# A change to a kernel

A Trainium2 kernel in Tile. Each change is traced through the code before it is run; then its result is given, and at the end why.

## The inputs

From the reference program:

~~~python
D_MODEL = 1024
BATCH = 1
SEQ = 256
DEPTH = 2
N_HEADS = 16
HEAD_DIM = D_MODEL // N_HEADS
Q_BLOCK = 128
MOBA_BLOCK = 256
MOBA_TOPK = 3
N_BUCKETS = 32
MAX_DISTANCE = 128
D_FF = 2816
N_EXPERTS = 8
TOP_K = 2
D_FF_EXPERT = 3584
N_DENSE = (DEPTH + 1) // 2
N_MOE = DEPTH // 2
RMS_EPS = 1e-6
NEG_BIG = -1e30
kernel_name = 'hybrid_stickbreak_moba_moe_block'
_drawn_inputs = setup_inputs
def setup_inputs(seed: int = 0) -> dict:
    key = jax.random.key(seed)
    ks = jax.random.split(key, 14)
    nrm = lambda k, shape, fan_in: jax.random.normal(k, shape, jnp.float32) * fan_in ** -0.5
    x = jax.random.normal(ks[0], (BATCH, SEQ, D_MODEL), jnp.float32)
    w_qkv = nrm(ks[1], (DEPTH, D_MODEL, 3 * D_MODEL), D_MODEL)
    w_o = nrm(ks[2], (DEPTH, D_MODEL, D_MODEL), D_MODEL)
    mixer_norm = 1.0 + 0.02 * jax.random.normal(ks[3], (DEPTH, D_MODEL), jnp.float32)
    ffn_norm = 1.0 + 0.02 * jax.random.normal(ks[4], (DEPTH, D_MODEL), jnp.float32)
    rel_bias = 0.5 * jax.random.normal(ks[5], (N_BUCKETS, N_HEADS), jnp.float32)
    w1 = nrm(ks[6], (N_DENSE, D_MODEL, D_FF), D_MODEL)
    w3 = nrm(ks[7], (N_DENSE, D_MODEL, D_FF), D_MODEL)
    w2 = nrm(ks[8], (N_DENSE, D_FF, D_MODEL), D_FF)
    router = nrm(ks[9], (N_MOE, D_MODEL, N_EXPERTS), D_MODEL)
    e_w1 = nrm(ks[10], (N_MOE, N_EXPERTS, D_MODEL, D_FF_EXPERT), D_MODEL)
    e_w3 = nrm(ks[11], (N_MOE, N_EXPERTS, D_MODEL, D_FF_EXPERT), D_MODEL)
    e_w2 = nrm(ks[12], (N_MOE, N_EXPERTS, D_FF_EXPERT, D_MODEL), D_FF_EXPERT)
    final_norm = 1.0 + 0.02 * jax.random.normal(ks[13], (D_MODEL,), jnp.float32)
    return {'x': x, 'w_qkv': w_qkv, 'w_o': w_o, 'mixer_norm': mixer_norm,
            'ffn_norm': ffn_norm, 'rel_bias': rel_bias, 'w1': w1, 'w3': w3, 'w2': w2,
            'router': router, 'e_w1': e_w1, 'e_w3': e_w3, 'e_w2': e_w2,
            'final_norm': final_norm}
def setup_inputs(seed=0):
    import zlib
    import numpy as np
    out = dict(_drawn_inputs(seed))
    spreads = {}
    factors = {}
    for name, (base, spread) in spreads.items():
        noise = np.random.default_rng([zlib.crc32(name.encode()), seed]).standard_normal(out[name].shape)
        drawn = base * np.exp(spread * noise) if base else spread * noise
        out[name] = __import__('jax').numpy.asarray(drawn.astype(out[name].dtype))
    for name, factor in factors.items():
        out[name] = (out[name] * factor).astype(out[name].dtype)
    return out
~~~

## The kernel

This version passes the check below. Parts that the changes do not touch are left out, as marked.

~~~python
# ... lines 1 to 3 stand in the diff
import concourse.tile as tile
from concourse import mybir
from concourse.bass import ds
from concourse._compat import with_exitstack
F32 = mybir.dt.float32
F32R = mybir.dt.float32r
BF16 = mybir.dt.bfloat16
AF = mybir.ActivationFunctionType
ALU = mybir.AluOpType
PSUM = bass.MemoryType.PSUM
P = 128
D = 1024
S = 256
NB = S // P
NC = D // P
NH = 16
DH = 64
DFF = 2816
NE = 8
DFE = 3584
FC = 512
EPS = 1e-6
BIG = 1e30
# ... lines 27 to 36 stand in the diff
    nc = tc.nc
    nc.scalar.preload_act_table_set("natural_log_exp_and_others")
    const = ctx.enter_context(tc.tile_pool(name="const", bufs=1))
    ring = ctx.enter_context(tc.tile_pool(name="ring", bufs=RING))
    split = ctx.enter_context(tc.tile_pool(name="split", bufs=4))
    act = ctx.enter_context(tc.tile_pool(name="act", bufs=1))
    small = ctx.enter_context(tc.tile_pool(name="small", bufs=2))
    psp = ctx.enter_context(tc.tile_pool(name="psp", bufs=1, space=PSUM))
    dramp = ctx.enter_context(tc.tile_pool(name="dramp", bufs=1, space=bass.MemoryType.DRAM))
    bank = [psp.tile([P, FC], F32, name=f"bank{i}") for i in range(8)]
    jobs = []
    def cols(w, f0, fn, nk=4):
        v = w.rearrange("(c p) f -> p c f", p=P)
        for c in range(0, NC, nk):
            jobs.append((v[:, c:c + nk, f0:f0 + fn], nk, fn))
    def rows(w, f0, fn):
        v = w[f0:f0 + fn].rearrange("(p j) d -> p j d", p=P)
        for j in range(0, fn // P, 2):
            jobs.append((v[:, j:j + 2], 2, D))
    def orows(w, r0, n=FC):
        v = w[r0:r0 + n].rearrange("(c p) d -> p c d", p=P)
        for j in range(0, n // P, 2):
            jobs.append((v[:, j:j + 2], 2, D))
    fcs = [(0, DFF % FC)] + [(f, FC) for f in range(DFF % FC, DFF, FC)]
    ecs = [(f, min(FC, DFE - f)) for f in range(0, DFE, FC)]
    for layer in range(2):
# ... lines 63 to 65 left out
        for g in range(2):
            orows(w_o[layer], g * 512)
        if layer == 0:
            for i, (f0, fn) in enumerate(fcs):
                cols(w1[0], f0, fn, 4 if fn == FC else 8)
                cols(w3[0], f0, fn, 4 if fn == FC else 8)
# ... lines 72 to 75 left out
    for e in range(NE):
        for f0, fn in ecs:
            cols(e_w1[0, e], f0, fn)
            cols(e_w3[0, e], f0, fn)
            if prev is not None:
                rows(e_w2[0, prev[0]], prev[1], prev[2])
            prev = (e, f0, fn)
    tail = e_w2[0, prev[0]][prev[1]:].rearrange("(p j) d -> p j d", p=P)
    jobs.append((tail[:, :, :FC], 4, FC))
    jobs.append((tail[:, :2, FC:], 2, FC))
    jobs.append((tail[:, 2:, FC:], 2, FC))
    def behind(*pairs):
        for a, b in pairs:
            if b is not None:
                tc.add_manual_dep(a.ins, b.ins.name,
# ... lines 91 to 117 stand in the diff
            k = min(nk, HALF // fn)
            for c0 in range(0, nk, k):
                wh = split.tile([P, HALF], F32R, name="wh")
                wl = split.tile([P, HALF], F32R, name="wl")
                m = k * fn
                src = t[:, c0 * fn:c0 * fn + m]
                if g is None:
                    i0 = nc.scalar.activation(wh[:, :m], src, AF.Copy)
                    i1 = nc.vector.tensor_sub(wl[:, :m], src, wh[:, :m].bitcast(F32))
                    if taken >= free:
                        behind((i0, hold[0]), (i1, hold[1]))
                else:
                    for c in range(k):
                        cs = slice(c * fn, (c + 1) * fn)
                        gc = gcol[:, g, got + c0 + c:got + c0 + c + 1]
                        i0 = nc.scalar.activation(wh[:, cs], src[:, cs], AF.Copy, scale=gc)
                        i1 = nc.vector.scalar_tensor_tensor(
                            wl[:, cs], src[:, cs], gc, wh[:, cs].bitcast(F32), op0=ALU.mult,
# ... lines 136 to 141 stand in the diff
            got += nk
        assert got == n
    def mm3(ps, s, m, start, stop):
        i0 = nc.tensor.matmul(ps, s[0], m[0], start=start, stop=False)
        nc.tensor.matmul(ps, s[0], m[1], start=False, stop=False)
        i1 = nc.tensor.matmul(ps, s[1], m[0], start=False, stop=stop)
        return i0, i1
    def split_out(src, h, l):
# ... lines 150 to 174 stand in the diff
                            pattern=[[1, P]], channel_multiplier=-1)
    iota = const.tile([P, P], BF16, name="iota")
    nc.gpsimd.iota(iota, pattern=[[1, P]], base=1, channel_multiplier=0,
                   allow_small_or_imprecise_dtypes=True)
    before = const.tile([P, NE, NE], BF16, name="before")
    nc.gpsimd.memset(before, 1.0)
    nc.gpsimd.affine_select(out=before, in_=before, compare_op=ALU.is_gt, fill=0.0, base=0,
                            pattern=[[1, NE], [-1, NE]], channel_multiplier=0)
    rv_d = dramp.tile([NH, P, NV], F32, name="rv_d")
    rb = op0.tile([N_BUCKETS, NH], F32, name="rb", bufs=1)
# ... lines 185 to 194 stand in the diff
                      ap=[[NV - 1, P], [P * NV, n], [1, S]])
# ... lines 196 to 225 stand in the diff
    def rms_row(pool, n, ps):
        for b in range(NB):
            nc.tensor.matmul(ps[:, b * P:(b + 1) * P], rms[n][b].to_broadcast([P, P]), ident,
                             start=b == 0, stop=b == NB - 1, skip_group_check=True)
        t = pool.tile([P, S], F32, name="rms_row", bufs=1)
        nc.scalar.activation(t, ps[:, :S], AF.Copy)
        return t
    def turned(ps, c, w):
        for m in range(4):
            to = ps[m // 2].rearrange("p (m b t) -> p m b t", b=NB, t=P)[:, m % 2]
            ms = slice(m * P, (m + 1) * P)
            for i, (a, z) in enumerate(((0, x_h), (0, x_l), (1, x_h))):
                nc.tensor.matmul(to, w[a][:, ms], z[:, :, c], start=c + i + m % 2 == 0,
                                 stop=c == NC - 1 and m % 2 == 1 and i == 2,
# ... lines 240 to 247 stand in the diff
        acc = [[bank[0], bank[1]], [bank[2], bank[7]]]
        qT, kT, vv = {}, {}, {}
        if not layer:
            identb = wp.tile([P, P], BF16, name="identb", bufs=1)
            nc.vector.tensor_copy(identb, ident)
            maskb = wp.tile([P, P], BF16, name="maskb", bufs=1)
# ... lines 254 to 256 left out
            tri = wp.tile([P, P], F32, name="tri", bufs=1)
            nc.gpsimd.memset(tri, -1.0)
            nc.gpsimd.affine_select(out=tri, in_=tri, compare_op=ALU.is_ge, fill=0.0, base=0,
                                    pattern=[[-1, P]], channel_multiplier=1)
            ntri = wp.tile([P, P], F32R, name="ntri", bufs=1)
            nc.vector.tensor_copy(ntri, tri)
            nones = wp.tile([P, P], F32R, name="nones", bufs=1)
# ... lines 264 to 273 stand in the diff
                for c, w in enumerate(stream(NC, layer)):
                    yield from turned(ps, c, w)
                for i in range(2):
                    nc.vector.scalar_tensor_tensor(
                        t[:, 2 * i:2 * i + 2], ps[i].rearrange("p (m t) -> p m t", t=S),
                        qs if part == 0 else 1.0,
                        row.unsqueeze(1).to_broadcast([P, 2, S]), op0=ALU.mult, op1=ALU.mult)
# ... lines 281 to 286 stand in the diff
            else:
                for c, w in enumerate(stream(NC, layer)):
                    for b in range(NB):
                        mm3(ps[b], xs(b, c), w, c == 0, c == NC - 1)
                        yield
            if part == 2:
                nc.scalar.activation(t[:, 0], ps[0], AF.Copy, scale=rs[0])
                nc.vector.tensor_scalar(t[:, 1], ps[1], rs[1], None, op0=ALU.mult)
                return
            nat = [op.tile([P, FC], F32, name="nat") for _ in range(NB)]
            nc.scalar.activation(nat[0], ps[0], AF.Copy, scale=rs[0])
            nc.vector.tensor_scalar(nat[1], ps[1], rs[1], None, op0=ALU.mult)
            for b in range(NB):
                for i in range(4):
                    nc.tensor.transpose(bank[2][:, i * P:(i + 1) * P],
                                        nat[b][:, i * P:(i + 1) * P], ident)
                nc.vector.tensor_scalar(t[:, :, b * P:(b + 1) * P],
                                        bank[2].rearrange("p (i t) -> p i t", t=P), qs, None,
                                        op0=ALU.mult)
        rot = [0]
        def next_bank(n):
            if not layer:
# ... lines 309 to 327 left out
        def stick(n):
# ... lines 329 to 332 left out
            nc.tensor.matmul(z[:, S:], k[:, P:], q[:, P:], start=False, stop=False,
                             skip_group_check=True)
            nc.tensor.matmul(z[:, :P], identb, maskb, start=False, stop=False,
                             skip_group_check=True)
            nc.tensor.matmul(z[:, S:], identb, maskb, start=False, stop=True,
                             skip_group_check=True)
# ... lines 339 to 348 left out
            for i, s in enumerate((sl, sh)):
                nc.tensor.matmul(z, ntri, s, start=False, stop=False, skip_group_check=True)
                nc.tensor.matmul(z[:, P:S], nones, s[:, S:], start=False, stop=i == 1,
                                 skip_group_check=True)
# ... lines 353 to 356 left out
        def soft(n):
# ... lines 358 to 361 left out
            nc.tensor.matmul(z[:, :P], q[:, :P], k[:, :P], start=True, stop=False,
                             skip_group_check=True)
# ... lines 364 to 368 left out
            halves = ((slice(0, P), slice(P, S)), (slice(P, 3 * P), slice(0, S)))
# ... lines 370 to 379 left out
            pt = next_bank(n)[:, :3 * P]
# ... lines 381 to 386 left out
        def w_out(g):
            def part(b, i, w):
                pr = g * 4 + i
                first = None
                for half in range(2):
                    i0, i1 = mm3(acc[b][half],
                        (oh_t[:, pr, b * P:(b + 1) * P], ol_t[:, pr, b * P:(b + 1) * P]),
                        tuple(a[:, half * FC:(half + 1) * FC] for a in w), pr == 0, pr == NC - 1)
                    first = first or i0
                return first, i1
            if g == 0:
                for i, w in enumerate(stream(4)):
                    for b in range(NB):
                        part(b, i, w)
# ... lines 401 to 403 left out
            for i in range(2):
                w = next(ws)
                for b in range(NB):
                    part(b, i, w)
                    yield
            ws = list(ws)
            for b in range(NB):
                for i in range(2):
                    first, final = part(b, i + 2, ws[i])
                if b:
                    behind((first, b0_last))
                b0_last = final
                for half in range(2):
                    hs = slice(half * FC, (half + 1) * FC)
                    nc.vector.tensor_add(ht[b][:, hs], ht[b][:, hs], acc[b][half])
                then(b)
        def chain(*gens):
            for x in gens:
                yield from x()
# ... lines 423 to 429 stand in the diff
        fill1 = w_out(0)
        fill2 = w_out(1)
        def pump(f, n):
            for _ in range(n):
                next(f, None)
        head = soft if layer else stick
        running = {}
# ... lines 437 to 442 stand in the diff
                next(running[s])
            pump(f, n // 2)
            if 0 <= s - 2 < NH:
                next(running[s - 2])
            pump(f, n - n // 2)
            if 0 <= s - 3 < NH:
                next(running.pop(s - 3), None)
        pools.close()
        mid()
        for _ in fill2:
            pass
    def gate_mul(t, p1, p3, n, rs=None):
# ... lines 455 to 457 left out
        else:
            nc.scalar.activation(t[:, :n], p1[:, :n], AF.Silu, scale=rs)
            nc.vector.scalar_tensor_tensor(t[:, :n], p3[:, :n], rs, t[:, :n], op0=ALU.mult,
                                           op1=ALU.mult)
        return t
    def hid_t(t, n, ps, a, c, apart=True):
        k = n // P
        tv = t[:, :n].rearrange("p (f j) -> p j f" if apart else "p (j f) -> p j f", j=k)
        for j in range(k):
            nc.tensor.transpose(ps[:, j * P:(j + 1) * P], tv[:, j], ident)
        split_out(ps[:, :n], a[:, :n], c[:, :n])
        return [(a[:, j * P:(j + 1) * P], c[:, j * P:(j + 1) * P]) for j in range(k)]
    def down(ps, hT, j, w, start, stop):
        for half in range(2):
            mm3(ps[half], hT[j], tuple(a[:, half * FC:(half + 1) * FC] for a in w),
                start and j == 0, stop and j == len(hT) - 1)
    def dense_ffn(pool, hold, then):
        y = [[bank[0], bank[1]], [bank[2], bank[7]]]
        pend = None
        last = len(fcs) - 1
        for i, (f0, n) in enumerate(fcs):
            if i == 0:
# ... lines 480 to 487 left out
                hT = [hid_t(hid[b], n, y[b][0], pool.tile([P, FC], F32R, name="hth"),
                            pool.tile([P, FC], F32R, name="htl"), False) for b in range(NB)]
            else:
# ... lines 491 to 495 left out
                hT = [[], []]
                for m in range(2):
                    u = [pool.tile([P, FC], F32, name="hid") for _ in range(2)]
                    for k in range(2):
                        nc.vector.tensor_mul(u[k].rearrange("p (m t) -> p m t", t=S),
                                             bank[3 + 2 * k + m].rearrange("p (m t) -> p m t", t=S),
# ... lines 502 to 505 left out
                    split_out(u[1], a, z)
                    for j in range(2):
                        for b in range(NB):
                            ts = slice(j * S + b * P, j * S + (b + 1) * P)
                            hT[b].append((a[:, ts], z[:, ts]))
            if pend is not None:
                for j, w in enumerate(stream(len(pend[0]))):
                    for b in range(NB):
                        down(y[b], pend[b], j, w, i == 1, False)
            pend = hT
        ws = list(stream(len(pend[0])))
        for b in range(NB):
            for j, w in enumerate(ws):
                down(y[b], pend[b], j, w, False, True)
            for half in range(2):
# ... lines 521 to 530 stand in the diff
    layer0.close()
    with tc.tile_pool(name="fp", bufs=4) as fp:
        dense_ffn(fp, hold, lambda b: hold.append(norm_t(b, 1)))
    mp = ctx.enter_context(tc.tile_pool(name="mp", bufs=1))
    rt = mp.tile([P, NC, NE], F32, name="rt")
    nc.gpsimd.dma_start(rt, router[0].rearrange("(c p) e -> p c e", p=P))
    nc.vector.tensor_mul(rt, rt, gcol[:, 3].unsqueeze(2).to_broadcast([P, NC, NE]))
    lg = mp.tile([P, NB, NE], F32, name="lg")
# ... lines 539 to 558 stand in the diff
        eq = mp.tile([P, NE, NE], BF16, name="eq")
        nc.vector.tensor_tensor(eq, oth, own, op=ALU.is_equal)
        nc.vector.tensor_mul(eq, eq, before)
# ... lines 562 to 582 stand in the diff
            nc.gpsimd.dma_start(t, src.partition_broadcast(P))
            gains.append(t)
    tiles = {}
    def bias(pool, n):
# ... lines 587 to 607 stand in the diff
    ex = mp.tile([P, 3, NB], F32, name="ex")
    gate = mp.tile([P, NB, NE], F32, name="gate")
    def gates():
        for i in range(2):
            behind((nc.vector.tensor_scalar(isk[:, i], rank, float(i), None, op0=ALU.is_equal),
                    held[1]))
            for b in range(NB):
                nc.vector.scalar_tensor_tensor(top[:, i, b], lg[:, b], rms[3][b], isk[:, i, b],
                                               op0=ALU.mult, op1=ALU.mult)
# ... lines 617 to 619 left out
        nc.vector.tensor_scalar(ex[:, 1], ex[:, 0], 1.0, None, op0=ALU.add)
        nc.vector.reciprocal(ex[:, 1], ex[:, 1])
        nc.vector.tensor_mul(ex[:, 2], ex[:, 0], ex[:, 1])
        for b in range(NB):
            nc.vector.tensor_scalar(gate[:, b], isk[:, 0, b], ex[:, 1, b:b + 1], None,
                                    op0=ALU.mult)
# ... lines 626 to 655 stand in the diff
        for b in range(NB):
            nc.tensor.matmul(ps[:, S:S + 1], pe[:, b].bitcast(F32), gate[:, b, e:e + 1],
# ... lines 658 to 664 stand in the diff
        nc.scalar.activation(yh, y[half], AF.Copy, scale=gs)
# ... lines 666 to 672 stand in the diff
            yh, yl = split_y(half, gs, out)
            for b in range(NB):
                ps = bank[7] if n % 2 else bank[2]
                n += 1
                nc.tensor.matmul(ps, pt[:, b], yl, start=True, stop=False)
                i0 = nc.tensor.matmul(ps, pt[:, b], yh, start=False, stop=True)
# ... lines 679 to 692 stand in the diff
            for bk in (b1, b3):
                if bk == b3:
                    held[:] = None, None
# ... lines 696 to 702 stand in the diff
                    down(y, hT, j, w, pend[0] == 0, pend[0] == len(ecs) - 1)
# ... lines 704 to 710 stand in the diff
                    for b in range(NB):
                        nc.tensor.matmul(cps[:, :NE], ones, sel[:, b], start=b == 0,
                                         stop=b == NB - 1)
                    most = mp.tile([P, 1], F32, name="most")
                    nc.vector.tensor_reduce(most, cps[:, :NE], axis=mybir.AxisListType.X,
                                            op=ALU.max)
# ... lines 717 to 730 stand in the diff
        nc.sync.dma_start(row[half][:1],
                          final_norm[half * FC:(half + 1) * FC].unsqueeze(0))
    most_v = nc.values_load(most_i[0:1, 0:1], min_val=0, max_val=S)
    def rest(e):
        gs = ep.tile([P, 1], F32, name="gs")
        scr = ring.tile([P, GRAN], F32, name="raw")
        scr2 = ring.tile([P, GRAN], F32, name="raw")
        pe = scr2[:, D + S:D + 2 * S].rearrange("p (b t) -> p b t", t=P)
        xe = scr2[:, :D].rearrange("p (c t) -> p c t", t=P)
        pt = scr2[:, D:D + S].rearrange("p (b t) -> p b t", t=P)
        for b in range(NB):
            nc.vector.tensor_scalar(pe[:, b], iota, pos2[:, b, ds(e, 1)], None, op0=ALU.is_equal)
        for b in range(NB):
            nc.tensor.transpose(bank[2][:, b * P:(b + 1) * P], pe[:, b], ident)
        nc.vector.tensor_copy(pt.rearrange("p b t -> p (b t)"), bank[2][:, :S])
        ge = ep.tile([P, NB], F32, name="ge")
# ... lines 747 to 750 left out
        nc.vector.tensor_copy(gs, bank[7][:, :1])
        for i in range(2):
            for c in range(4):
                cc = 4 * i + c
                for b in range(NB):
                    nc.tensor.matmul(bank[3 + i][:, c * P:(c + 1) * P],
                                     hn[b][:, cc * P:(cc + 1) * P], pe[:, b],
                                     start=b == 0 and c == 0, stop=b == NB - 1 and c == 3,
                                     skip_group_check=True)
            nc.vector.tensor_copy(xe[:, 4 * i:4 * i + 4].rearrange("p c t -> p (c t)"),
                                  bank[3 + i])
        for i, (f0, n) in enumerate(ecs):
# ... lines 763 to 765 left out
                    t = ring.tile([P, GRAN], F32, name="raw")
# ... lines 767 to 772 left out
            hT = scr[:, D:D + FC]
            hv = hid.rearrange("p (f j) -> p j f", j=4)
            for j in range(4):
                nc.tensor.transpose(bank[2][:, j * P:(j + 1) * P], hv[:, j], ident)
            nc.vector.tensor_copy(hT, bank[2])
            wv = e_w2[0][ds(e, 1), f0:f0 + n].rearrange("o (p j) d -> p (o j) d", p=P)
            for j in range(0, 4, 2):
                t = ring.tile([P, GRAN], F32, name="raw")
                tv = t.rearrange("p (c f) -> p c f", f=D)
                nc.sync.dma_start(tv, wv[:, j:j + 2])
                for k in range(2):
                    for half in range(2):
                        nc.tensor.matmul(bank[5 + half], hT[:, (j + k) * P:(j + k + 1) * P],
                                         tv[:, k, half * FC:(half + 1) * FC],
                                         start=i == 0 and j + k == 0,
                                         stop=i == len(ecs) - 1 and j + k == 3)
        yf = scr[:, :D]
        for half in range(2):
            hs = slice(half * FC, (half + 1) * FC)
            nc.vector.tensor_scalar(yf[:, hs], bank[5 + half], gs, None, op0=ALU.mult)
            for b in range(NB):
                nc.tensor.matmul(bank[3 + b], pt[:, b], yf[:, hs], start=True, stop=True)
                nc.vector.tensor_add(ht[b][:, hs], ht[b][:, hs], bank[3 + b])
    with tc.If(most_v > P):
        with tc.For_i(0, NE) as e:
            rest(e)
    ss = small.tile([P, NB, 2], F32, name="ss2")
    for half in range(2):
# ... lines 801 to 807 stand in the diff
                                 accum_out=ss[:, b, half:half + 1])
    for b in range(NB):
        behind((nc.vector.tensor_mul(ht[b][:, :FC], ht[b][:, :FC], bank[3]), i1))
        ms = small.tile([P, 1], F32, name="ms")
        nc.vector.tensor_scalar(ms, ss[:, b, 0:1], 1.0 / D, EPS, op0=ALU.mult, op1=ALU.add)
        i1 = nc.vector.scalar_tensor_tensor(ms, ss[:, b, 1:2], 1.0 / D, ms, op0=ALU.mult,
# ... lines 814 to 816 left out
        nc.scalar.activation(hn[b][:, :FC], ht[b][:, :FC], AF.Copy, scale=rs)
        nc.sync.dma_start(out[0, b * P:(b + 1) * P, :FC], hn[b][:, :FC])
        nc.vector.scalar_tensor_tensor(hn[b][:, FC:], ht[b][:, FC:], rs, bank[4],
                                       op0=ALU.mult, op1=ALU.mult)
        nc.sync.dma_start(out[0, b * P:(b + 1) * P, FC:], hn[b][:, FC:])
_INS = ['x', 'w_qkv', 'w_o', 'mixer_norm', 'ffn_norm', 'rel_bias', 'w1', 'w3', 'w2', 'router',
        'e_w1', 'e_w3', 'e_w2', 'final_norm']
_OUTS = [((1, S, D), 'float32')]
def _bucket_onehot():
    import numpy as np
    dist = np.arange(S - 1, -1, -1)
# ... lines 828 to 833 left out
def kernel(**inputs):
# ... lines 835 to 842 left out
    for name, a in given:
        arrays[f"in_{name}_dram"] = a
        args.append(nc.dram_tensor(f"in_{name}_dram", a.shape, _mybir.dt.from_np(a.dtype), kind="ExternalInput").ap())
    for i, (shape, dtype) in enumerate(_OUTS):
        dt = _mybir.dt.from_np(_np.dtype(dtype))
        args.append(nc.dram_tensor(f"out_{i}_dram", shape, dt, kind="ExternalOutput").ap())
# ... lines 849 to 853 left out
~~~

## The check

Each version is built for the chip and then run in the instruction-level simulator with its race detector on. The run must end, and the outputs must be finite and agree with the reference within bounds. A version can fail by a data race, a semaphore race, a deadlock, NaN or inf, wrong values, a read of memory that it has not written, or a refusal by the build. The simulator fills memory that was never written with NaN and refuses most reads of bytes that still belong to an earlier tile. Tile gives a tile its slot at its first write; tiles of one tag take their slots in the order in which the code first writes them, while other ready work may be reordered; a deadlock over slots is found when the kernel is built. The race detector takes semaphore waits and drains, with what follows from them, as order. Queue order serves between TensorE's matmuls and transposes, except in the row-tile case below; on another engine it does not order a compute instruction's write after an earlier compute instruction's read, whatever the distance. It also counts as data races, when nothing orders them, two engines on one PSUM bank and 32-partition quadrant, reads included; two matmuls from different row tiles of one tiling mode into one bank and quadrant; and two Pool instructions in which different Q7 cores both read or both write the same 16 partitions, the cores being counted from each operand's start partition. A wait on an engine's compute instruction covers its earlier compute instructions. Most reads of SBUF or PSUM bytes last written under another tensor's name are refused, padding included.

## Change 1, to the kernel above

~~~diff
--- before.py
+++ after.py
@@ -1,3 +1,4 @@
+import collections
 import math
 from contextlib import ExitStack
 import concourse.bass as bass
@@ -27,10 +28,13 @@
 N_BUCKETS = 32
 MAX_DISTANCE = 128
 RING = 9
-RING2 = 6
+RING1, RING2, RING3 = 1, 3, 3
 GRAN = 2048
 HALF = GRAN // 2
 NV = 384
+WARM = 6
+WARMS = 1, 1, 1
+MIDDLE = 6
 @with_exitstack
 def block_kernel(ctx: ExitStack, tc: tile.TileContext, x, w_qkv, w_o, mixer_norm, ffn_norm,
                  rel_bias, w1, w3, w2, router, e_w1, e_w3, e_w2, final_norm, onehot, out):
@@ -91,27 +95,28 @@
                                   mybir.DependencyInfo(mybir.DependencyClass.NoSync,
                                                        mybir.DependencyReason.DATA),
                                   reason="issue order")
-    held = [None, None]
+    held, recent = [None, None], [None]
     loaded, n_loaded, n_used = [], [0], [0]
-    more = []
+    slots_of = collections.deque([ring] * RING)
+    def more_ring(name, n, side=None):
+        pool = tc.tile_pool(name=name, bufs=n, side=side, reuse_waits="tile")
+        slots_of.extendleft([ctx.enter_context(pool)] * n)
+        load_ahead()
     def load_next():
-        i = n_loaded[0]
-        if i >= len(jobs):
-            return
-        src, nk, fn = jobs[i]
-        if more and (i - more[1]) % (RING + RING2) < RING2:
-            t = more[0].tile([P, GRAN], F32, name="raw2")
-        else:
-            t = ring.tile([P, GRAN], F32, name="raw")
+        src, nk, fn = jobs[n_loaded[0]]
+        pool = slots_of.popleft()
+        slots_of.append(pool)
+        t = pool.tile([P, GRAN], F32, name="raw")
         nc.sync.dma_start(t[:, :nk * fn].rearrange("p (c f) -> p c f", f=fn), src)
         loaded.append(t)
         n_loaded[0] += 1
+    def load_ahead():
+        while n_loaded[0] < min(n_used[0] + len(slots_of), len(jobs)):
+            load_next()
     def stream(n, g=None, hold=(None, None), free=2):
         got = taken = 0
         while got < n:
-            ahead = RING + (RING2 if more else 0)
-            while n_loaded[0] < min(n_used[0] + ahead, len(jobs)):
-                load_next()
+            load_ahead()
             t = loaded[n_used[0]]
             _, nk, fn = jobs[n_used[0]]
             n_used[0] += 1
@@ -136,6 +141,7 @@
                             op1=ALU.subtract)
                         if taken >= free:
                             behind((i0, hold[0]), (i1, hold[1]))
+                recent[0] = i0
                 taken += 1
                 for c in range(k):
                     yield wh[:, c * fn:(c + 1) * fn], wl[:, c * fn:(c + 1) * fn]
@@ -150,25 +156,38 @@
         return (nc.scalar.activation(h, src, AF.Copy),
                 nc.vector.tensor_sub(l, src, h.bitcast(F32)))
     ht = [act.tile([P, D], F32, name=f"h{b}") for b in range(NB)]
+    op = ctx.enter_context(tc.tile_pool(name="op", bufs=2))
+    oh_t, ol_t = (op.tile([P, NC, S], F32R, name=n, bufs=1) for n in ("oh_t", "ol_t"))
+    xpool = ExitStack()
+    xp = xpool.enter_context(tc.tile_pool(name="xp", bufs=1, side="right"))
     layer0 = ExitStack()
     op0 = layer0.enter_context(tc.tile_pool(name="op0", bufs=2))
     grow = op0.tile([4 * NC, P], F32, name="grow", bufs=1)
     nc.scalar.dma_start(grow[:2 * NC], mixer_norm.rearrange("l (c p) -> (l c) p", p=P))
     nc.scalar.dma_start(grow[2 * NC:], ffn_norm.rearrange("l (c p) -> (l c) p", p=P))
     for b in range(NB):
-        nc.sync.dma_start(ht[b], x[0, b * P:(b + 1) * P])
+        for hs in (slice(0, FC), slice(FC, D)):
+            nc.sync.dma_start(ht[b][:, hs], x[0, b * P:(b + 1) * P, hs])
         load_next()
+    ones = const.tile([P, P], BF16, name="ones")
+    nc.vector.memset(ones, 1.0)
+    def warm(n, ps, after=None):
+        i0 = after
+        for _ in range(n):
+            i0 = nc.tensor.matmul(ps, ones, ones.unsqueeze(1).to_broadcast([P, 4, P]),
+                                  start=True, stop=True)
+            behind((i0, after))
+        return i0
+    warm(WARM, bank[6])
     ident = const.tile([P, P], F32, name="ident")
     nc.gpsimd.memset(ident, 0.0)
     nc.gpsimd.affine_select(out=ident, in_=ident, compare_op=ALU.not_equal, fill=1.0, base=0,
                             pattern=[[-1, P]], channel_multiplier=1)
-    nc.tensor.transpose(bank[7][:, :4 * NC], grow, ident[:4 * NC, :4 * NC])
+    warm(4, bank[6], nc.tensor.transpose(bank[7][:, :4 * NC], grow, ident[:4 * NC, :4 * NC]))
     gcol = const.tile([P, 4, NC], F32, name="gcol")
     nc.vector.tensor_copy(gcol.rearrange("p n c -> p (n c)"), bank[7][:, :4 * NC])
     mhalf = const.tile([P, 1], F32, name="mhalf")
     nc.gpsimd.memset(mhalf, -0.5)
-    ones = const.tile([P, P], BF16, name="ones")
-    nc.gpsimd.memset(ones, 1.0)
     stri = const.tile([P, P], BF16, name="stri")
     nc.gpsimd.memset(stri, 1.0)
     nc.gpsimd.affine_select(out=stri, in_=stri, compare_op=ALU.is_gt, fill=0.0, base=0,
@@ -185,10 +204,11 @@
     nc.gpsimd.dma_start(rb, rel_bias)
     oh = op0.tile([N_BUCKETS, S], F32, name="oh", bufs=1)
     nc.gpsimd.dma_start(oh, onehot)
-    nc.tensor.matmul(bank[7][:NH, :S], rb, oh, start=True, stop=True)
     rv = op0.tile([NH, NV], F32, name="rv", bufs=1)
     nc.gpsimd.memset(rv[:, S:], BIG)
-    nc.vector.tensor_scalar(rv[:, :S], bank[7][:NH, :S], -1.0, None, op0=ALU.mult)
+    def bias_rows():
+        nc.tensor.matmul(bank[7][:NH, :S], rb, oh, start=True, stop=True)
+        nc.vector.tensor_scalar(rv[:, :S], bank[7][:NH, :S], -1.0, None, op0=ALU.mult)
     def bias_tile(pool, h0, n):
         t = pool.tile([P, n, S], F32, name="bias")
         src = bass.AP(tensor=rv_d.tensor, offset=rv_d.offset + h0 * P * NV + P - 1,
@@ -196,30 +216,32 @@
         nc.gpsimd.dma_start(t, src)
         return t
     hn = [act.tile([P, D], F32, name=f"hn{b}") for b in range(NB)]
-    x_h = act.tile([P, NB, NC, P], F32R, name="x_h")
-    x_l = act.tile([P, NB, NC, P], F32R, name="x_l")
+    x_h = xp.tile([P, NB, NC, P], F32R, name="x_h")
+    x_l = xp.tile([P, NB, NC, P], F32R, name="x_l")
     xh, xl = ([t[:, b] for b in range(NB)] for t in (x_h, x_l))
     rms = [[const.tile([P, 1], F32, name=f"rms{n}{b}") for b in range(NB)] for n in range(4)]
     def rnorm(b, n):
         ss = small.tile([P, 1], F32, name="ss")
-        tmp = xl[b].rearrange("p c t -> p (c t)") if n == 3 else hn[b]
+        tmp = sp[1][:, :D] if n == 3 else hn[b]
         i0 = nc.scalar.activation(tmp, ht[b], AF.Square, accum_out=ss)
         ms = small.tile([P, 1], F32, name="ms")
         nc.vector.tensor_scalar(ms, ss, 1.0 / D, EPS, op0=ALU.mult, op1=ALU.add)
         nc.gpsimd.tensor_tensor(rms[n][b], ms, mhalf, op=ALU.pow)
         return i0
+    turned_last = [None]
     def turn(b, i):
         ps = bank[3 + 2 * b + i]
         for c in range(4):
-            nc.tensor.transpose(ps[:, c * P:(c + 1) * P],
+            turned_last[0] = nc.tensor.transpose(ps[:, c * P:(c + 1) * P],
                                 ht[b][:, (4 * i + c) * P:(4 * i + c + 1) * P], ident)
         return ps
-    def norm_t(b, n):
+    def norm_t(b, n, rms_too=True):
         for i in range(2):
             i0, i1 = split_out(turn(b, i),
                                xh[b][:, 4 * i:4 * i + 4].rearrange("p c t -> p (c t)"),
                                xl[b][:, 4 * i:4 * i + 4].rearrange("p c t -> p (c t)"))
-        behind((rnorm(b, n), i0))
+        if rms_too:
+            behind((rnorm(b, n), i0))
         return i0, i1
     def xs(b, c):
         return xh[b][:, c], xl[b][:, c]
@@ -240,8 +262,9 @@
                                  skip_group_check=True)
             if m % 2:
                 yield
-    def attention(layer, op, oh_t, ol_t, hold, bias, late, mid, then):
-        pools = ExitStack()
+    def attention(layer, hold, bias, early, late, mid, then):
+        first, pools = ExitStack(), ExitStack()
+        gp = first.enter_context(tc.tile_pool(name=f"gp{layer}", bufs=1, side="right"))
         wp = pools.enter_context(tc.tile_pool(name=f"wp{layer}", bufs=2))
         rs = rms[layer]
         qs = -0.125 if layer else 0.125
@@ -264,10 +287,10 @@
             nc.vector.tensor_scalar(nones, ones, -1.0, None, op0=ALU.mult)
         def project(g, part, banks=(0, 1)):
             if part == 2:
-                t = wp.tile([P, NB, FC], F32, name="v")
+                t = (wp if g else gp).tile([P, NB, FC], F32, name="v", bufs=1)
                 vv[g] = t
             else:
-                t = wp.tile([P, 4, S], F32, name="qT" if part == 0 else "kT")
+                t = (wp if g else gp).tile([P, 4, S], F32, name="qT" if part == 0 else "kT", bufs=1)
                 (qT, kT)[part][g] = t
             ps = [bank[i] for i in banks]
             if part < 2 and (g, part) != (0, 0):
@@ -281,6 +304,9 @@
                 return
             if (g, part) == (0, 0):
                 ws = list(stream(NC, layer, hold[0]))
+                if not layer:
+                    for b in range(NB):
+                        behind((rnorm(b, 0), recent[0]))
                 for b in range(NB):
                     for c, w in enumerate(ws):
                         mm3(ps[b], xs(b, c), w, c == 0, c == NC - 1)
@@ -423,7 +449,8 @@
         for _ in project(0, 0):
             pass
         row = rms_row(wp, layer, bank[7])
-        for _ in project(0, 1):
+        early()
+        for _ in project(0, 1, (5, 6)):
             pass
         fill0 = chain(lambda: project(0, 2), lambda: project(1, 0), lambda: project(1, 1),
                       lambda: project(1, 2))
@@ -437,6 +464,7 @@
         for s in range(NH + 3):
             f, n = (fill0, 7 if s < 8 else 4) if s < 11 else (fill1, 2) if s < 15 else (fill2, 1)
             if s == 12:
+                first.close()
                 late()
             if s < NH:
                 running[s] = head(s)
@@ -521,10 +549,9 @@
                 hs = slice(half * FC, (half + 1) * FC)
                 nc.vector.tensor_add(ht[b][:, hs], ht[b][:, hs], y[b][half])
             then(b)
-    hold = [norm_t(b, 0) for b in range(NB)]
-    def heads_out(pool):
-        return [pool.tile([P, NC, S], F32R, name=n, bufs=1) for n in ("oh_t", "ol_t")]
-    attention(0, op0, *heads_out(op0), hold, None, lambda: None, lambda: None,
+    hold = [norm_t(b, 0, False) for b in range(NB)]
+    sp = [t.rearrange("p c t -> p (c t)") for t in (oh_t, ol_t)]
+    attention(0, hold, None, bias_rows, lambda: None, lambda: None,
               lambda b: hold.append(norm_t(b, 2)))
     hold = hold[2:]
     nc.gpsimd.dma_start(rv_d, rv.unsqueeze(1).to_broadcast([NH, P, NV]))
@@ -539,20 +566,20 @@
     rank = mp.tile([P, NB, NE], F32, name="rank")
     sel = mp.tile([P, NB, NE], BF16, name="sel")
     slot = mp.tile([P, NB, NE], F32, name="slot")
-    def route(b):
+    raws = [None, None, None]
+    def logits(b, after, between=None):
         lps = bank[0][:, b * NE:(b + 1) * NE]
-        for i in range(2):
-            ps = turn(b, i)
-            xt = hn[b][:, i * FC:(i + 1) * FC]
-            if i:
-                nc.vector.tensor_copy(xt, ps)
-            else:
-                i0 = nc.scalar.activation(xt, ps, AF.Copy)
-            for c in range(4):
-                nc.tensor.matmul(lps, xt[:, c * P:(c + 1) * P], rt[:, 4 * i + c],
-                                 start=c + i == 0, stop=c == 3 and i == 1)
-        behind((rnorm(b, 3), i0))
-        nc.vector.tensor_copy(lg[:, b], lps)
+        for c in range(NC):
+            if c == MIDDLE and between:
+                i0 = between()
+                behind((i0, after))
+                after = i0
+            i0 = nc.tensor.matmul(lps, hn[b][:, c * P:(c + 1) * P], rt[:, c], start=c == 0,
+                                  stop=c == NC - 1)
+            behind((i0, after))
+            after = i0
+        return i0, nc.vector.tensor_copy(lg[:, b], lps)
+    def ranks(b):
         oth = lg[:, b].unsqueeze(1).to_broadcast([P, NE, NE])
         own = lg[:, b].unsqueeze(2).to_broadcast([P, NE, NE])
         gt = mp.tile([P, NE, NE], BF16, name="gt")
@@ -562,21 +589,55 @@
         nc.vector.tensor_tensor(gt, oth, own, op=ALU.is_gt)
         nc.vector.tensor_add(gt, gt, eq)
         nc.vector.tensor_reduce(rank[:, b], gt, axis=mybir.AxisListType.X, op=ALU.add)
-        nc.vector.tensor_scalar(sel[:, b], rank[:, b], 2.0, None, op0=ALU.is_lt)
-        pps = bank[4 if b == 0 else 6][:, :NE]
+        return nc.vector.tensor_scalar(sel[:, b], rank[:, b], 2.0, None, op0=ALU.is_lt)
+    def numbers(b):
+        pps = bank[5 + b][:, :NE]
         if b:
             nc.tensor.matmul(pps, ones, sel[:, 0], start=True, stop=False)
-        i1 = nc.tensor.matmul(pps, stri, sel[:, b], start=b == 0, stop=True)
+        i0 = nc.tensor.matmul(pps, stri, sel[:, b], start=b == 0, stop=True)
         nc.vector.scalar_tensor_tensor(slot[:, b], pps, 1.0, sel[:, b], op0=ALU.add,
-                                            op1=ALU.mult)
-        for half in range(2):
-            hs = slice(half * FC, (half + 1) * FC)
-            i0 = nc.scalar.activation(hn[b][:, hs], ht[b][:, hs], AF.Copy, scale=rms[3][b])
-            nc.gpsimd.tensor_mul(hn[b][:, hs], hn[b][:, hs], gains[half])
-        held[0] = i0
-        counted.append(i1)
+                                       op1=ALU.mult)
+        return i0
+    def normed(b, half, dve):
+        hs = slice(half * FC, (half + 1) * FC)
+        if dve:
+            return nc.vector.scalar_tensor_tensor(hn[b][:, hs], ht[b][:, hs], rms[3][b],
+                                                  gains[half], op0=ALU.mult, op1=ALU.mult)
+        i0 = nc.scalar.activation(hn[b][:, hs], ht[b][:, hs], AF.Copy, scale=rms[3][b])
+        nc.gpsimd.tensor_mul(hn[b][:, hs], hn[b][:, hs], gains[half])
+        return i0
+    def route(b):
+        for i in range(2):
+            ps = turn(b, i)
+            xt = hn[b][:, i * FC:(i + 1) * FC]
+            if i and b:
+                nc.vector.tensor_copy(xt, ps)
+            else:
+                i0 = nc.scalar.activation(xt, ps, AF.Copy)
+        raws[b] = i0
+        if not b:
+            warm(WARMS[0], bank[1])
+            return
+        squares = [rnorm(0, 3), rnorm(1, 3)]
+        behind((squares[0], raws[1]), (squares[1], squares[0]))
+        i0, _ = logits(0, turned_last[0])
+        i0 = warm(WARMS[1], bank[7], i0)
+        r0 = ranks(0)
+        behind((normed(0, 0, True), r0))
+        i0, _ = logits(1, i0, lambda: numbers(0))
+        i0 = warm(WARMS[2], bank[7], i0)
+        i1 = normed(0, 1, False)
+        behind((i1, squares[1]))
+        i2 = normed(1, 0, False)
+        behind((i2, i1))
+        r1 = ranks(1)
+        behind((normed(1, 1, True), r1))
+        held[0] = i2
+        raws[2] = i0
     counted, gains = [], []
     def load_gains():
+        xpool.close()
+        more_ring("ring3", RING3, "right")
         for half in range(2):
             t = op.tile([P, FC], F32, name="nat")
             src = ffn_norm[1, half * FC:(half + 1) * FC]
@@ -587,21 +648,15 @@
         if n % 2 == 0:
             tiles[n // 2] = bias_tile(pool, n, 2)
         return tiles[n // 2][:, n % 2]
-    def more_ring():
-        more.extend([ctx.enter_context(tc.tile_pool(name="ring2", bufs=RING2)), n_loaded[0]])
-        while n_loaded[0] < n_used[0] + RING + RING2:
-            load_next()
-    op = ctx.enter_context(tc.tile_pool(name="op1", bufs=2))
-    oh_t, ol_t = heads_out(op)
-    attention(1, op, oh_t, ol_t, hold[2:], bias, load_gains, more_ring, route)
+    more_ring("ring1", RING1)
+    attention(1, hold[2:], bias, lambda: None, load_gains, lambda: more_ring("ring2", RING2), route)
     ep = ctx.enter_context(tc.tile_pool(name="ep", bufs=2))
-    sp = [t.rearrange("p c t -> p (c t)") for t in (oh_t, ol_t)]
-    hts = [[sp[1][:, (2 * i + j) * FC:(2 * i + j + 1) * FC] for j in range(2)] for i in range(2)]
-    ys = [sp[0][:, i * FC:(i + 1) * FC] for i in range(2)]
-    pes = [sp[0][:, D + (2 + i) * S:D + (3 + i) * S].rearrange("p (b t) -> p b t", t=P)
-           for i in range(2)]
-    pts = [sp[0][:, D + i * S:D + (i + 1) * S].rearrange("p (b t) -> p b t", t=P)
-           for i in range(2)]
+    eh, el = (sp[0][:, i * D:(i + 1) * D].rearrange("p (c t) -> p c t", t=P) for i in range(2))
+    hts = [sp[1][:, i * FC:(i + 1) * FC] for i in range(2)]
+    ys = [ep.tile([P, FC], F32R, name=n, bufs=1) for n in ("yh", "yl")]
+    pe, pt = (sp[1][:, D + i * S:D + (i + 1) * S].rearrange("p (b t) -> p b t", t=P)
+              for i in range(2))
+    one = sp[1][:1, D + 2 * S:D + 2 * S + P]
     top = mp.tile([P, 2, NB, NE], F32, name="top")
     tv = mp.tile([P, 2, NB], F32, name="tv")
     isk = mp.tile([P, 2, NB, NE], F32, name="isk")
@@ -626,30 +681,37 @@
             nc.vector.scalar_tensor_tensor(gate[:, b], isk[:, 1, b], ex[:, 2, b:b + 1],
                                            gate[:, b], op0=ALU.mult, op1=ALU.add)
     def gather(e, banks, later=None):
-        eh, el = xh[e % 2], xl[e % 2]
-        pe = pes[e % 2]
         for b in range(NB):
             i1 = nc.vector.tensor_scalar(pe[:, b], iota, slot[:, b, e:e + 1], None,
                                          op0=ALU.is_equal)
         if e == 0:
             held[1] = i1
+        def part(b, i):
+            first = None
+            ps = bank[banks[i]]
+            for c in range(4):
+                cc = 4 * i + c
+                i0 = nc.tensor.matmul(ps[:, c * P:(c + 1) * P], hn[b][:, cc * P:(cc + 1) * P],
+                                      pe[:, b].bitcast(F32), start=b == 0 and c == 0,
+                                      stop=b == NB - 1 and c == 3, skip_group_check=True)
+                first = first or i0
+                if e or b:
+                    behind((i0, later))
+            return first, i0
+        if e == 0:
+            behind((part(0, 0)[0], later))
+            i0 = numbers(1)
+            behind((part(0, 1)[0], i0))
+            later = i0
         for i in range(2):
             ps = bank[banks[i]]
             for b in range(NB):
-                for c in range(4):
-                    cc = 4 * i + c
-                    i0 = nc.tensor.matmul(ps[:, c * P:(c + 1) * P],
-                                          hn[b][:, cc * P:(cc + 1) * P], pe[:, b].bitcast(F32),
-                                          start=b == 0 and c == 0, stop=b == NB - 1 and c == 3,
-                                          skip_group_check=True)
-                    if e or i or c > 1:
-                        behind((i0, later))
+                if e or b:
+                    part(b, i)
             split_out(ps, eh[:, 4 * i:4 * i + 4].rearrange("p c t -> p (c t)"),
                       el[:, 4 * i:4 * i + 4].rearrange("p c t -> p (c t)"))
-        return eh, el, pe
-    def slots(e, pe):
+    def slots(e):
         ps = bank[2]
-        pt = pts[e % 2]
         gs = ep.tile([P, 1], F32, name="gs")
         for b in range(NB):
             nc.tensor.transpose(ps[:, b * P:(b + 1) * P], pe[:, b].bitcast(F32), ident)
@@ -658,7 +720,7 @@
                              start=b == 0, stop=b == NB - 1, skip_group_check=True)
         nc.scalar.activation(pt.rearrange("p b t -> p (b t)"), ps[:, :S], AF.Copy)
         nc.scalar.activation(gs, ps[:, S:S + 1], AF.Copy)
-        return pt, gs
+        return gs
     y = [bank[0], bank[1]]
     def split_y(half, gs, out):
         yh, yl = out
@@ -666,7 +728,7 @@
         nc.vector.scalar_tensor_tensor(yl, y[half], gs, yh.bitcast(F32), op0=ALU.mult,
                                        op1=ALU.subtract)
         return yh, yl
-    def scatter(pt, gs, halves=(0, 1), out=ys):
+    def scatter(gs, halves=(0, 1), out=ys):
         n = 0
         for half in halves:
             hs = slice(half * FC, (half + 1) * FC)
@@ -679,14 +741,11 @@
                 i1 = nc.vector.tensor_add(ht[b][:, hs], ht[b][:, hs], ps)
         return i0, i1
     pend, done = None, None
-    eh, el, pe = gather(0, (3, 4), counted[1])
-    nxt = None
+    gather(0, (3, 4), raws[2])
     k = 0
     most_v = None
     pos2 = mp.tile([P, NB, NE], F32, name="pos2")
     for e in range(NE):
-        if e:
-            eh, el, pe = nxt
         for i, (f0, n) in enumerate(ecs):
             b1, b3 = (5, 6) if k % 2 == 0 else (3, 4)
             k += 1
@@ -696,7 +755,9 @@
                 for c, w in enumerate(stream(NC, hold=held)):
                     _, last = mm3(bank[bk], (eh[:, c], el[:, c]), w, c == 0, c == NC - 1)
                 if pend is not None and bk == b1:
-                    hT = hid_t(pend[1], FC, bank[pend[2]], *hts[k % 2])
+                    hT = hid_t(pend[1], FC, bank[pend[2]], *hts)
+            if i == len(ecs) - 1 and e + 1 < NE:
+                gather(e + 1, (2, 7), last)
             t = gate_mul(op.tile([P, FC], F32, name="nat"), bank[b1], bank[b3], n)
             if pend is not None:
                 for j, w in enumerate(stream(4)):
@@ -704,7 +765,7 @@
             pend = (i, t, b1)
             if i == 0:
                 if done is not None:
-                    scatter(*done)
+                    scatter(done)
                 else:
                     gates()
                     cps = bank[2]
@@ -717,14 +778,9 @@
                     most_i = mp.tile([P, 1], mybir.dt.int32, name="most_i")
                     nc.vector.tensor_copy(most_i, most)
                     nc.vector.tensor_scalar(pos2, slot, -float(P), None, op0=ALU.add)
-                    place = slots(e, pe)
-                done = place
-            if i == 3 and e + 1 < NE:
-                nxt = gather(e + 1, (2, 7), last)
-                place = slots(e + 1, nxt[2])
-    hT = hid_t(pend[1], FC, bank[pend[2]], *hts[(k + 1) % 2])
+                done = slots(e)
+    hT = hid_t(pend[1], FC, bank[pend[2]], *(sp[0][:, i * FC:(i + 1) * FC] for i in range(2)))
     row = [op.tile([P, FC], F32, name="nat") for _ in range(2)]
-    one = pes[NE % 2][:1, 0]
     nc.gpsimd.tensor_scalar(one, ident[:1], 0.0, 1.0, op0=ALU.mult, op1=ALU.add)
     one = one.bitcast(F32)
     for half in range(2):
@@ -801,7 +857,7 @@
         hs = slice(half * FC, (half + 1) * FC)
         for j, w in enumerate(stream(4)):
             mm3(y[half], hT[j], w, False, j == 3)
-        i0, i1 = scatter(*done, (half,), (ys, hts[k % 2])[half])
+        i0, i1 = scatter(done, (half,), hts if half else ys)
         behind((nc.tensor.matmul(bank[3 + half], one, row[half][:1], start=True, stop=True), i0))
         for b in range(NB):
             nc.scalar.activation(hn[b][:, hs], ht[b][:, hs], AF.Square,
~~~

### Trace

1. The hunks in order.
- Constants: `RING1, RING2, RING3 = 1, 3, 3`, `WARM`, `WARMS`, `MIDDLE`.
- Loader: the deque `slots_of`, with `more_ring` adding pools and `load_ahead` doing the loads.
- `stream` records `recent[0]`.
- Pools: `op`, `oh_t` and `ol_t` open early, `xp` opens on the right side, and `ones` moves to a VectorE memset. `warm` writes bank 6.
- `bias_rows` becomes a function on bank 7. `rnorm` for n == 3 writes `sp[1]`. `norm_t` may skip the rms.
- `attention` gains `gp` and `early`. `project(0, 1)` moves to banks 5 and 6.
- `route` is broken into `logits`, `ranks`, `numbers` and `normed`, on banks 0, 5, 6, with warms on 1 and 7.
- `load_gains` closes `xpool` and opens `ring3`.
- The views `eh`, `el`, `hts`, `pe`, `pt`, `one` are laid anew over `sp`.
- `gather` calls `numbers(1)`. `slots` and `scatter` lose arguments. The next gather moves to the last chunk of an expert.

2. Loader deque. It starts with nine entries of `ring`. Each load pops the front and appends it, so the front is always the entry used longest ago. `more_ring("ring1", 1)` puts one new entry in front, making ten. With `ring3` there are 13, with `ring2` 16. Does each pool come round in step with its own `bufs`? Every pool holds exactly n entries for n slots, and its tiles are split in load order, so in effect its tile i reuses the slot of its tile i-n.

3. `late()` at s == 12 of layer 1. By then `fill1` has been pumped twice, and an `orows` tile gives two chunks (`k = min(2, 1024 // 1024) = 1`). If the left-out yield of `w_out(0)` stands per part, one chunk of a tile is still unsplit. `load_ahead` then makes four loads: three into `ring3`, and the fourth into the slot of that tile. Is that a cycle? The fourth load waits for the ScalarE and VectorE reads of the old tile, and those depend on data already loaded and on `split` slots, not on the new load. No cycle appears in the printed lines.

4. Right-side pools. `xp` opens first, then `gp0` opens and closes, `gp1` opens and `first.close()` precedes `late()`, which closes `xpool`. That is a proper stack. Is anything in `gp` or `x_h` still to be read? `fill0` needs 4 × 16 yields and one more call to finish; it gets 8 × 7 + 3 × 4 = 68. At s == 12 the live heads are 9 and above, which belong to group 1, in `wp`. Both closures come after the last traced reader.

5. Start of the kernel. `ones` is written by `nc.vector.memset(ones, 1.0)` before `warm` reads it. The warm output in bank 6 is read by nobody; `turn(1, 1)` later overwrites that bank. The moving operand is `[P, 4, P]`, 512 columns, one bank as the Trainium skill's PSUM page requires. `ident` is written before the transpose of `grow`.

6. Layer 0 rms. With `norm_t(b, 0, False)`, who writes `rms[0]` before its readers? `behind((rnorm(b, 0), recent[0]))` stands in `project(0, 0)`, ahead of the copies scaled by `rs[0]` and of `rms_row`. The writer comes first. `bias_rows` writes `rv[:, :S]` through `early()`, and `rv` is sent to `rv_d` after attention 0, so that order also holds.

7. `route(0)`: turns on banks 3 and 4, both ScalarE copies into `hn[0]`, warm into bank 1 after the adds have read `acc[0][1]`. `route(1)`: turns on banks 5 and 6, then both squares into `sp[1][:, :D]`. Those bytes are `ol_t` under its own name, and the readers in `w_out(0)` are traced earlier, so Tile orders the write after them.

8. Logits. `logits(0, ...)` accumulates in `bank[0][:, 0:8]` and is copied out; `logits(1, ...)` uses columns 8 to 15 with its own `start`. At c == 6 `between()` runs `numbers(0)`, on bank 5, waiting for `sel[:, 0]` from `ranks(0)`. `ranks(0)` needs only the copy of the first logits, so TensorE does not wait on itself. `numbers(0)` writes `slot[:, 0]` only. `hn[1]` is overwritten by `normed(1, ...)` after `logits(1)` is traced.

9. `slot[:, 1]`: who writes it? In the old code `route(b)` wrote `slot[:, b]` for both b. Now `ranks(1)` writes `rank[:, 1]` and `sel[:, 1]` only, and the rest of `route(1)` calls no `numbers(1)`. The sole call is in `gather`, under `if e == 0`.

10. `gather(0, (3, 4), raws[2])` run by hand. The first lines are the loop `nc.vector.tensor_scalar(pe[:, b], iota, slot[:, b, e:e + 1], None, op0=ALU.is_equal)`. Trip b = 0 reads `slot[:, 0, 0:1]`, which is written. Trip b = 1 reads `slot[:, 1, 0:1]`. Only after that loop and the definition of `part` comes `behind((part(0, 0)[0], later))` and then `i0 = numbers(1)`, which holds the write of `slot[:, 1]`.

11. Could the dependency still run the other way? Tile takes its dependencies from the order of tracing. Read first and write second makes the write wait for the read, never the reverse. The `behind` edges order `part(0, 1)` after `numbers(1)` on TensorE and say nothing of the VectorE compare. Nor does any printed line set `slot` to a value beforehand: `slot = mp.tile([P, NB, NE], F32, name="slot")` is followed by no memset, and the `scalar_tensor_tensor` in `numbers` is its only writer before this point. So for e = 0 the scalar operand of b = 1 is memory that this tile never wrote. It is NaN fill, or bytes from a pool that lay there before `mp`, such as `fp`. This occurs on every schedule.

12. Remaining places. For e = 1 and later `slot[:, 1]` is written, so the defect belongs to expert 0. `eh` and `el` over `sp[0]` are single now, but the next gather is traced after the last up-projection matmul of the expert. `pe` is rewritten after `slots(e)` has read it in chunk 0. `pt` is rewritten by `slots` only after `scatter(done)`. The final `hT` takes `sp[0]` after the last reads of `eh`.

13. Weighing. The read of `slot[:, 1, 0:1]` before `numbers(1)` is certain and is met at the start of the expert phase. Were the read let through, a NaN compared with `is_equal` would leave the second block's selection empty and give wrong values later, but the unwritten read comes first. The partial ring tile of step 3 is a lesser doubt. The forecast is a refusal for reading memory not written under this tile.

Verdict before the run: it reads memory that it has not written, or goes out of bounds (chance of passing: 4 in 100).

### Result

The version read memory that it had not written, or went out of bounds.

~~~text
RuntimeError: Attempt to read data for sbuf tensor slot_3320 (id: 429) accessed memory that's potentially conflicting with
  - rms_row_1538 (line 252, id: 219)
~~~

## Trying a fix

Steps 9 to 11 found this fault: the refused `slot_3320` (id 429) is read through `slot[:, 1, 0:1]` before `numbers(1)`, and the bytes still belong to `rms_row_1538` (id 219, line 252). Only the b = 1 compare must follow `numbers(1)`; `part(0, i)` needs block 0 alone.

~~~diff
--- before.py
+++ after.py
@@ -682,9 +682,9 @@
                                            gate[:, b], op0=ALU.mult, op1=ALU.add)
     def gather(e, banks, later=None):
-        for b in range(NB):
-            i1 = nc.vector.tensor_scalar(pe[:, b], iota, slot[:, b, e:e + 1], None,
-                                         op0=ALU.is_equal)
-        if e == 0:
-            held[1] = i1
+        def pick(b):
+            return nc.vector.tensor_scalar(pe[:, b], iota, slot[:, b, e:e + 1], None,
+                                           op0=ALU.is_equal)
+        for b in range(NB if e else 1):
+            pick(b)
         def part(b, i):
             first = None
@@ -704,4 +704,5 @@
             behind((part(0, 1)[0], i0))
             later = i0
+            held[1] = pick(1)
         for i in range(2):
             ps = bank[banks[i]]
~~~

For expert 0 the compare of block 1 is now traced after `numbers(1)` writes `slot[:, 1]` and before `part(1, i)` reads `pe[:, 1]`. `held[1]` remains the last compare, and `numbers(1)` depends on none of the splits held behind it, so no cycle appears. No tile or byte is added. The residual risk is a fault later in the expert phase, hidden by this stop, in the new `sp` views or the ring pools. Chance of passing: 87 in 100.

The patched version passed the check.

The run confirms that tracing the b = 1 compare after `numbers(1)` ends the refusal and that no later fault was hidden; the patched version was not run on a chip. The patch cures the fault: the read now takes the stored value. It gives up the freedom of expert 0's second compare to run before `numbers(1)`, which the data forbid anyway. The order of `part(0, 0)`, `numbers(1)` and `part(0, 1)` stays.

## Why change 1 failed

Tile makes a read depend on a write only where the write is traced first; a later write merely waits for the read, and the check refuses most reads of bytes last written under another tile's name. Before the change `route(b)` stored `slot[:, b]` for both blocks ahead of `gather`. A chip would be harmed too (not run): expert 0 would pick second-block tokens by stale numbers.

The trace in hindsight. Step 9 decided it by asking who writes `slot[:, 1]`, and step 10 placed the read ahead of `numbers(1)`. Recounted: 9 + 1 + 3 + 3 = 16 ring entries; four loads at `late()` (13 allowed, 9 held beyond `n_used`); 8 × 7 + 3 × 4 = 68 calls against 64 yields and one more.

Step 11 left the old bytes open between NaN fill and a former pool "such as `fp`"; the bytes were those of `rms_row`, likely the tile of `dense_ffn` from `fp`, since `mp` opens right after that pool closed. The NaN branch in step 13 was conditional and did not arise. Step 3 rested on the left-out yield of `w_out(0)`; the patched version keeps that loader and passes, which settles the doubt for the check.

To carry over. When a change moves the write of any part of a tile, find the first traced read of that part and confirm that the write is traced ahead of it; an issue-order edge cannot supply that dependency.
